# A change to a kernel

A Trainium2 kernel in Tile. Each change is traced through the code before it is run; then its result is given, and at the end why.

## The inputs

From the reference program:

~~~python
D_MODEL = 1024
BATCH = 1
SEQ = 256
DEPTH = 2
GRID_W = 64
NA_HEADS = 8
NA_HEAD_DIM = 64
NA_WIDTH = NA_HEADS * NA_HEAD_DIM
NA_KH = 8
NA_KW = 16
NA_QB = 16
NA_KB = NA_QB + NA_KW
NA_NCB = GRID_W // NA_QB
HY_WIDTH = D_MODEL - NA_WIDTH
D_MIX = NA_WIDTH + HY_WIDTH
SHORT_CONV = 3
FILTER_EMB = 33
FILTER_ORDER = 64
DECAY_TARGET = 1e-2
FAST_DECAY_PCT = 0.3
SLOW_DECAY_PCT = 1.5
MAX_DECAY = math.log(DECAY_TARGET) / FAST_DECAY_PCT
MIN_DECAY = math.log(DECAY_TARGET) / SLOW_DECAY_PCT
D_FF = 2816
PLE_DIM = 256
EPS = 1e-6
kernel_name = 'hybrid_na_hyena_macaron_block'
_drawn_inputs = setup_inputs
def setup_inputs(seed: int = 0) -> dict:
    key = jax.random.key(seed)
    ks = iter(jax.random.split(key, 40))
    def nrm(shape, scale):
        return jax.random.normal(next(ks), shape, jnp.float32) * scale
    def gain(shape):
        return 1.0 + nrm(shape, 0.02)
    D = DEPTH
    return {
        'x': nrm((BATCH, SEQ, D_MODEL), 1.0),
        'p': nrm((DEPTH, BATCH, SEQ, PLE_DIM), 1.0),
        'g_ffa': gain((D, D_MODEL)),
        'w_ffa_gate': nrm((D, D_MODEL, D_FF), D_MODEL ** -0.5),
        'w_ffa_up': nrm((D, D_MODEL, D_FF), D_MODEL ** -0.5),
        'w_ffa_down': nrm((D, D_FF, D_MODEL), D_FF ** -0.5),
        'g_mix': gain((D, D_MODEL)),
        'w_in': nrm((D, D_MODEL, 3 * NA_WIDTH + 3 * HY_WIDTH), D_MODEL ** -0.5),
        'na_rpb': nrm((D, NA_HEADS, 2 * NA_KH - 1, 2 * NA_KW - 1), 0.02),
        'w_sc': nrm((D, SHORT_CONV, 3 * HY_WIDTH), SHORT_CONV ** -0.5),
        'b_sc': nrm((D, 3 * HY_WIDTH), 0.02),
        'w_f1': nrm((D, FILTER_EMB, FILTER_ORDER), FILTER_EMB ** -0.5),
        'b_f1': nrm((D, FILTER_ORDER), 0.02),
        'w_f2': nrm((D, FILTER_ORDER, FILTER_ORDER), FILTER_ORDER ** -0.5),
        'b_f2': nrm((D, FILTER_ORDER), 0.02),
        'w_f3': nrm((D, FILTER_ORDER, FILTER_ORDER), FILTER_ORDER ** -0.5),
        'b_f3': nrm((D, FILTER_ORDER), 0.02),
        'w_f4': nrm((D, FILTER_ORDER, 2 * HY_WIDTH), FILTER_ORDER ** -0.5),
        'filt_freq': gain((D, FILTER_ORDER)),
        'hy_bias': nrm((D, HY_WIDTH), 1.0),
        'g_out': gain((D, D_MIX)),
        'w_out': nrm((D, D_MIX, D_MODEL), D_MIX ** -0.5),
        'g_ffb': gain((D, D_MODEL)),
        'w_ffb_gate': nrm((D, D_MODEL, D_FF), D_MODEL ** -0.5),
        'w_ffb_up': nrm((D, D_MODEL, D_FF), D_MODEL ** -0.5),
        'w_ffb_down': nrm((D, D_FF, D_MODEL), D_FF ** -0.5),
        'g_ple': gain((D, D_MODEL)),
        'w_ple_gate': nrm((D, D_MODEL, D_MODEL), D_MODEL ** -0.5),
        'w_ple_proj': nrm((D, PLE_DIM, D_MODEL), PLE_DIM ** -0.5),
        'g_final': gain((D_MODEL,)),
    }
def setup_inputs(seed=0):
    import zlib
    import numpy as np
    out = dict(_drawn_inputs(seed))
    spreads = {}
    factors = {'g_ffa': 3.857,
     'na_rpb': 5.227,
     'b_f1': 8.0,
     'b_f2': 8.0,
     'b_f3': 8.0,
     'filt_freq': 8.0,
     'g_out': 9.646,
     'g_ffb': 7.36,
     'g_ple': 64.0,
     'g_final': 8.604}
    for name, (base, spread) in spreads.items():
        noise = np.random.default_rng([zlib.crc32(name.encode()), seed]).standard_normal(out[name].shape)
        drawn = base * np.exp(spread * noise) if base else spread * noise
        out[name] = __import__('jax').numpy.asarray(drawn.astype(out[name].dtype))
    for name, factor in factors.items():
        out[name] = (out[name] * factor).astype(out[name].dtype)
    return out
~~~

## The kernel

This version passes the check below. Lines that stand in the diff are not repeated here, as marked.

~~~python
import math
from contextlib import ExitStack
import numpy as np
import concourse.bass as bass
import concourse.tile as tile
from concourse import mybir
from concourse.masks import make_identity
from concourse._compat import with_exitstack
F32 = mybir.dt.float32
F32R = mybir.dt.float32r
I32 = mybir.dt.int32
AF = mybir.ActivationFunctionType
ALU = mybir.AluOpType
AX = mybir.AxisListType
P = 128
T = 256
D = 1024
DEPTH = 2
KD = D // P
DFF = 2816
NF = DFF // P
NH = 8
# ... lines 23 to 28 stand in the diff
PIECES = 2 * NF + 2 * 11 + 12 + 4 + 4 + 1
INV2PI = float(np.float32(1.0 / (2.0 * math.pi)))
MAGIC = 12582912.0
C1 = 6.28125
C2 = float(np.float32(round((2.0 * math.pi - C1) * 2**20) / 2**20))
C3 = float(np.float32(2.0 * math.pi - C1 - C2))
PI_LO = 3.1415925
@with_exitstack
def hybrid_trunk(ctx: ExitStack, tc: tile.TileContext, w, xT, pT, rpb, small, wf, zT, dft, idft, decay, out):
    nc = tc.nc
# ... lines 39 to 51 stand in the diff
        return f"{s}{uid[0]}"
    def bank():
        return psp.tile([P, 512], F32, tag="ps", name=nm("ps"))
    def t2(dt=F32, s="t"):
        return k2.tile([P, 512], dt, tag="k2", name=nm(s))
    def t1(dt=F32, s="s"):
        return k1.tile([P, T], dt, tag="k1", name=nm(s))
    def v2(ap):
        return ap.rearrange("p (a b) -> p a b", a=2)
    def f(ap):
        return ap.bitcast(F32)
    def mm3(o, lh, ll, rh, rl, start, stop):
        PE.matmul(o, lh, rh, start=start, stop=False)
        PE.matmul(o, lh, rl, start=False, stop=False)
        PE.matmul(o, ll, rh, start=False, stop=stop)
    def split(src, h, l):
# ... lines 68 to 112 stand in the diff
        def next(self):
            if self.at % 16 == 0:
                self.cur = piece()
            h, l = self.cur[self.at % 16 // HALF]
# ... lines 117 to 194 stand in the diff
            V.tensor_mul(a, s, gu[:, T:])
# ... lines 196 to 203 stand in the diff
            for k in range(NF):
                wh, wl = ws.next()
# ... lines 206 to 247 stand in the diff
            a = t1()
            V.tensor_scalar(a, ps, col(i, C_BF + n), col(i, C_FREQ), op0=ALU.add, op1=ALU.mult)
            q = t1()
            V.tensor_scalar(q, a, INV2PI, MAGIC, op0=ALU.mult, op1=ALU.add)
            V.tensor_scalar(q, q, -MAGIC, None, op0=ALU.add)
            for cc in (C1, C2, C3):
                V.scalar_tensor_tensor(a, q, -cc, a, op0=ALU.mult, op1=ALU.add)
            V.tensor_scalar(a, a, PI_LO, -PI_LO, op0=ALU.min, op1=ALU.max)
            y = t1()
# ... lines 257 to 313 stand in the diff
            for k in range(4):
                c = 4 * half + k
                h, l = got[k // 2]
                h = h[:, (k % 2) * 4 : (k % 2) * 4 + 4].rearrange("p a b -> p (a b)")
                l = l[:, (k % 2) * 4 : (k % 2) * 4 + 4].rearrange("p a b -> p (a b)")
# ... lines 319 to 349 stand in the diff
            split(q[:, T:], kh, kl)
            qh, ql = t2(F32R), t2(F32R)
            G.memset(f(qh), 0.0)
            G.memset(f(ql), 0.0)
            for par in range(2):
                rs, cs = slice(64 * par, 64 * par + 64), slice(T * par, T * par + T)
                split(q[rs, :T], qh[rs, cs], ql[rs, cs])
# ... lines 357 to 371 stand in the diff
                mm3(b[:, tt * T : (tt + 1) * T], qh[:, qs], ql[:, qs], kh, kl, True, True)
            s = t2()
            V.scalar_tensor_tensor(v2(s), v2(b), 0.125, bias, op0=ALU.mult, op1=ALU.add)
            mx = sp.tile([P, 2], F32, tag="mx", name=nm("mx"))
            V.tensor_reduce(mx, v2(s), axis=AX.X, op=ALU.max, negate=True)
            e = t2()
            su = sp.tile([P, 2], F32, tag="su", name=nm("su"))
            for tt in range(2):
                cs = slice(tt * T, (tt + 1) * T)
                S.activation(e[:, cs], s[:, cs], AF.Exp, bias=mx[:, tt : tt + 1], accum_out=su[:, tt : tt + 1])
            ri = sp.tile([P, 2], F32, tag="ri", name=nm("ri"))
# ... lines 383 to 389 stand in the diff
            for kt in range(2):
                for tt in range(2):
                    PE.transpose(
                        b[:, kt * T + tt * P : kt * T + (tt + 1) * P],
                        e[:, tt * T + kt * P : tt * T + (kt + 1) * P],
                        ident,
                    )
            h, l = t2(F32R), t2(F32R)
# ... lines 398 to 404 stand in the diff
            for par in range(2):
                for kt in range(2):
                    cs = slice((pair % 2) * 256 + par * P, (pair % 2) * 256 + (par + 1) * P)
                    ks = slice(kt * T, (kt + 1) * T)
# ... lines 409 to 435 stand in the diff
                    y[:, : T - 1], uu[:, 1:], col(i, C_SC + 24 + ch), y[:, : T - 1], op0=ALU.mult, op1=ALU.add
# ... lines 437 to 478 stand in the diff
            for m in (a, 2 + a):
                b = bank()
                for tt in range(2):
# ... lines 482 to 511 stand in the diff
            for n, m in enumerate((0, 2, 1, 3)):
                cs = slice(c * P, (c + 1) * P)
                mm3(ps, yf[m][0][:, cs], yf[m][1][:, cs], idft_h[:, m], idft_l[:, m], n == 0, n == 3)
# ... lines 515 to 523 stand in the diff
        ph, pl = t2(F32R), t2(F32R)
        split(pr, ph, pl)
        wp = Tiles()
        pps = []
        for c in range(0, KD, 2):
            b = bank()
            for j in range(2):
                for k in range(2):
                    wh, wl = wp.next()
                    ks = slice(k * T, (k + 1) * T)
                    mm3(b[:, j * T : (j + 1) * T], wh, wl, ph[:, ks], pl[:, ks], k == 0, k == 1)
# ... lines 535 to 548 stand in the diff
            S.activation(s, g, AF.Sigmoid)
# ... lines 550 to 572 stand in the diff
        nc.sync.dma_start(out[c], o)
# ... lines 574 to 596 stand in the diff
    fw = (fb[None, :] * wv[:, None]).astype(np.float32)
    zT = np.zeros((P, T), np.float32)
    zT[:33] = np.concatenate([tl[:, None], np.cos(fw), -np.sin(fw)], axis=1).T
    deltas = np.abs(np.linspace(math.log(1e-2) / 1.5, math.log(1e-2) / 0.3, HY, dtype=np.float32))
# ... lines 601 to 613 stand in the diff
def _weights(a):
    out = np.empty((DEPTH * PIECES * 16, P, P), np.float32)
    at = 0
    def put(t):
        nonlocal at
        t = t.reshape(-1, P, P)
        out[at : at + len(t)] = t
        at += len(t)
    def swiglu(i, s):
        g, u = _tiles(a[f"w_ff{s}_gate"][i]), _tiles(a[f"w_ff{s}_up"][i])
        put(np.stack([g, u], axis=1))
        put(_tiles(a[f"w_ff{s}_down"][i]))
    for i in range(DEPTH):
# ... lines 627 to 634 stand in the diff
        put(wo[:, 4:])
        swiglu(i, "b")
        put(_tiles(a["w_ple_proj"][i]))
        put(_tiles(a["w_ple_gate"][i]))
    assert at == len(out)
    return np.ascontiguousarray(out.reshape(-1, 16, P, P).transpose(0, 2, 1, 3)).reshape(-1, P, 16 * P)
def _layout(a):
    small = np.zeros((P, DEPTH * NCOL + 8), np.float32)
    def cols(v):
        return v.reshape(-1, P).T
    for i in range(DEPTH):
        b = i * NCOL
        for c, name in ((C_FFA, "g_ffa"), (C_MIX, "g_mix"), (C_OUT, "g_out"), (C_FFB, "g_ffb"), (C_PLE, "g_ple")):
            small[:, b + c : b + c + 8] = cols(a[name][i])
        for j in range(3):
            small[:, b + C_SC + 12 * j : b + C_SC + 12 * (j + 1)] = cols(a["w_sc"][i, j])
        small[:, b + C_BSC : b + C_BSC + 12] = cols(a["b_sc"][i])
        small[:, b + C_HYB : b + C_HYB + 4] = cols(a["hy_bias"][i])
        for j, name in enumerate(("b_f1", "b_f2", "b_f3", "filt_freq")):
            small[:64, b + C_BF + j] = a[name][i]
    small[:, DEPTH * NCOL :] = cols(a["g_final"])
    wf = np.zeros((DEPTH, P, 3 * P + 2 * HY), np.float32)
    for i in range(DEPTH):
        wf[i, :33, 0:64] = a["w_f1"][i]
        wf[i, :64, P : P + 64] = a["w_f2"][i]
        wf[i, :64, 2 * P : 2 * P + 64] = a["w_f3"][i]
# ... lines 661 to 667 stand in the diff
        "xT": a["x"][0].T.reshape(KD, P, T),
        "pT": a["p"][:, 0].transpose(0, 2, 1),
        "rpb": rpb,
        "small": small,
        "wf": wf,
        "zT": zT,
        "dft": dft,
        "idft": idft,
        "decay": decay,
    }
def kernel(**inputs):
    import concourse.bacc as bacc
    from concourse.bass_utils import run_bass_kernel_spmd
    arrays = {k: np.ascontiguousarray(v) for k, v in _layout({k: np.asarray(v) for k, v in inputs.items()}).items()}
    nc = bacc.Bacc("TRN2", target_bir_lowering=False, num_devices=1)
    args = [
        nc.dram_tensor(f"in_{k}", list(v.shape), mybir.dt.from_np(v.dtype), kind="ExternalInput").ap()
        for k, v in arrays.items()
    ]
    args.append(nc.dram_tensor("out_T", [KD, P, T], F32, kind="ExternalOutput").ap())
    with tile.TileContext(nc) as tc:
        hybrid_trunk(tc, *args)
    r = run_bass_kernel_spmd(nc, [{f"in_{k}": v for k, v in arrays.items()}], core_ids=[0])
    return np.ascontiguousarray(r.results[0]["out_T"].reshape(D, T).T).reshape(1, T, D)
~~~

## The check

Each version is built for the chip and then run in the instruction-level simulator with its race detector on. The run must end, and the outputs must be finite and agree with the reference within bounds. A version can fail by a data race, a semaphore race, a deadlock, NaN or inf, wrong values, a read of memory that it has not written, or a refusal by the build. The simulator fills memory that was never written with NaN and refuses most reads of bytes that still belong to an earlier tile. Tile gives a tile its slot at its first write; tiles of one tag take their slots in the order in which the code first writes them, while other ready work may be reordered; a deadlock over slots is found when the kernel is built.

## Change 1, to the kernel above

~~~diff
--- before.py
+++ after.py
@@ -23,6 +23,7 @@
 HY = 512
 EPS = 1e-6
 HALF = 8
+ORDERED = set()
 C_FFA, C_MIX, C_OUT, C_FFB, C_PLE = 0, 8, 16, 24, 32
 C_SC, C_BSC, C_HYB, C_BF, C_FREQ = 40, 76, 88, 92, 95
 NCOL = 96
@@ -39,13 +40,15 @@
     V, S, G, PE = nc.vector, nc.scalar, nc.gpsimd, nc.tensor
     cp = ctx.enter_context(tc.tile_pool(name="const", bufs=1))
     rawp = ctx.enter_context(tc.tile_pool(name="raw", bufs=3))
-    whp = ctx.enter_context(tc.tile_pool(name="wh", bufs=5))
-    wlp = ctx.enter_context(tc.tile_pool(name="wl", bufs=5))
-    k2 = ctx.enter_context(tc.tile_pool(name="k2", bufs=28))
-    k1 = ctx.enter_context(tc.tile_pool(name="k1", bufs=16))
+    whp = ctx.enter_context(tc.tile_pool(name="wh", bufs=6))
+    wlp = ctx.enter_context(tc.tile_pool(name="wl", bufs=6))
+    k2 = ctx.enter_context(tc.tile_pool(name="k2", bufs=36))
+    k1 = ctx.enter_context(tc.tile_pool(name="k1", bufs=18))
     sp = ctx.enter_context(tc.tile_pool(name="small", bufs=8))
     bp = ctx.enter_context(tc.tile_pool(name="bias", bufs=2))
     psp = ctx.enter_context(tc.tile_pool(name="ps", bufs=8, space=bass.MemoryType.PSUM))
+    if ORDERED:
+        ctx.enter_context(tc.manual_schedule(engines=ORDERED))
     uid = [0]
     def nm(s):
         uid[0] += 1
@@ -68,45 +71,59 @@
         S.copy(h, src)
         V.tensor_sub(l, src, f(h))
     sm = cp.tile([P, DEPTH * NCOL + 8], F32, name="sm")
-    nc.sync.dma_start(sm, small)
     x = [cp.tile([P, T], F32, name=f"x{c}") for c in range(KD)]
-    for c in range(KD):
-        nc.sync.dma_start(x[c], xT[c])
     def col(i, c):
         return sm[:, i * NCOL + c : i * NCOL + c + 1]
-    ident = cp.tile([P, P], F32, name="ident")
-    make_identity(nc, ident)
     onesf = cp.tile([P, P], F32, name="onesf")
     V.memset(onesf, 1.0)
     ones = cp.tile([P, P], F32R, name="ones")
     V.tensor_copy(ones, onesf)
-    xgh = [cp.tile([P, T], F32R, name=f"xgh{c}") for c in range(KD)]
-    xgl = [cp.tile([P, T], F32R, name=f"xgl{c}") for c in range(KD)]
+    warm = sp.tile([P, 2], F32, tag="warm", name="warm")
+    S.activation(warm, onesf[:, 0:2], AF.Silu)
+    ident = cp.tile([P, P], F32, name="ident")
+    make_identity(nc, ident)
     rb = cp.tile([P, T], F32, name="rb")
     acc = cp.tile([P, T], F32, name="acc")
     dft_h = cp.tile([P, 2, 512], F32R, name="dft_h")
     dft_l = cp.tile([P, 2, 512], F32R, name="dft_l")
     idft_h = cp.tile([P, 4, T], F32R, name="idft_h")
     idft_l = cp.tile([P, 4, T], F32R, name="idft_l")
-    spec = [[cp.tile([P, 512], F32, name=f"spec{i}_{m}") for m in range(5)] for i in range(DEPTH)]
+    spec = [cp.tile([P, 512], F32, name=f"spec{m}") for m in range(4)]
     class Stream:
         n = 0
-    def piece():
+        halves = 0
+        pool_every = 0
+    def low(l, src, h):
+        Stream.halves += 1
+        e = G if Stream.pool_every and Stream.halves % Stream.pool_every == 0 else V
+        e.tensor_sub(l, src, f(h))
+    def load():
         raw = rawp.tile([P, 16, P], F32, tag="raw", name=nm("raw"))
         src = w[Stream.n].rearrange("p (a b) -> p a b", b=P)
-        if Stream.n < 2:
+        if Stream.n == 0:
+            nc.sync.dma_start(sm, small)
+            for q in range(4):
+                nc.sync.dma_start(raw[:, 4 * q : 4 * q + 4], src[:, 4 * q : 4 * q + 4])
+                for c in ((0, 1, 2), (3, 4, 5, 6, 7), (), ())[q]:
+                    nc.sync.dma_start(x[c], xT[c])
+        elif Stream.n == 1:
             nc.sync.dma_start(raw[:, :HALF], src[:, :HALF])
             nc.sync.dma_start(raw[:, HALF:], src[:, HALF:])
         else:
             nc.sync.dma_start(raw, src)
         Stream.n += 1
-        got = []
-        for hf in range(2):
-            h = whp.tile([P, HALF, P], F32R, tag="wh", name=nm("wh"))
-            l = wlp.tile([P, HALF, P], F32R, tag="wl", name=nm("wl"))
-            split(raw[:, hf * HALF : (hf + 1) * HALF], h, l)
-            got.append((h, l))
-        return got
+        return raw
+    def parted(raw, hf, step):
+        h = whp.tile([P, HALF, P], F32R, tag="wh", name=nm("wh"))
+        l = wlp.tile([P, HALF, P], F32R, tag="wl", name=nm("wl"))
+        for a in range(0, HALF, step):
+            src = raw[:, hf * HALF + a : hf * HALF + a + step]
+            S.copy(h[:, a : a + step], src)
+            low(l[:, a : a + step], src, h[:, a : a + step])
+        return h, l
+    def piece():
+        raw = ahead.pop() if ahead else load()
+        return [parted(raw, hf, 4 if Stream.n == 1 else HALF) for hf in range(2)]
     class Tiles:
         def __init__(self):
             self.at, self.cur = 0, None
@@ -117,78 +134,87 @@
             j = self.at % HALF
             self.at += 1
             return h[:, j], l[:, j]
-    def square_into(dst, src, first):
-        if first:
-            G.tensor_mul(dst, src, src)
+    sumsq = []
+    scaled = []
+    def inputs():
+        xs = list(scaled)
+        scaled.clear()
+        return [t[:, :T] for t in xs], [t[:, T:] for t in xs]
+    def square_into(c):
+        if c == 0:
+            G.tensor_mul(acc, x[0], x[0])
+            sumsq.clear()
+            return
+        q = t1(s="q")
+        S.activation(q, x[c], AF.Square)
+        if c < KD - 1:
+            G.tensor_add(acc, acc, q)
         else:
-            q = t1(s="q")
-            S.activation(q, src, AF.Square)
-            G.tensor_add(dst, dst, q)
+            sumsq.extend([acc, q])
     def prep(i, cg, c):
         g = col(i, cg + c)
-        S.activation(xgh[c], x[c], AF.Copy, scale=g)
-        V.scalar_tensor_tensor(xgl[c], x[c], g, f(xgh[c]), op0=ALU.mult, op1=ALU.subtract)
-        square_into(acc, x[c], c == 0)
-    def rsqrt(dst, v, tmp):
-        b = tmp(I32)
+        hl = t2(F32R, "xg")
+        S.activation(hl[:, :T], x[c], AF.Copy, scale=g)
+        V.scalar_tensor_tensor(hl[:, T:], x[c], g, f(hl[:, :T]), op0=ALU.mult, op1=ALU.subtract)
+        scaled.append(hl)
+        square_into(c)
+    def rsqrt(v):
+        def tmp(dt=F32):
+            return sp.tile([P, 2], dt, tag="rt", name=nm("rt"), bufs=12)
+        b, y, hv = tmp(I32), tmp(I32), tmp()
         V.tensor_scalar(b, v.bitcast(I32), 1, None, op0=ALU.logical_shift_right)
-        y = tmp(I32)
         V.tensor_scalar(y, b, -1.0, float(0x5F3759DF), op0=ALU.mult, op1=ALU.add)
+        V.tensor_scalar(hv, v, -0.5, None, op0=ALU.mult)
         y = y.bitcast(F32)
-        hv = tmp(F32)
-        V.tensor_scalar(hv, v, -0.5, None, op0=ALU.mult)
         for it in range(3):
-            q = tmp(F32)
+            q, r, o = tmp(), tmp(), tmp()
             V.tensor_tensor(q, y, y, op=ALU.mult)
-            r = tmp(F32)
             V.tensor_tensor(r, q, hv, op=ALU.mult)
-            o = dst if it == 2 else tmp(F32)
             V.scalar_tensor_tensor(o, r, 1.5, y, op0=ALU.add, op1=ALU.mult)
             y = o
-    def sums(a):
-        ah, al = t1(F32R), t1(F32R)
-        split(a, ah, al)
-        return ah, al
-    def rstd(dst, a, n, want_col=False):
-        ah, al = sums(a)
-        ps = bank()
-        PE.matmul(ps[:, :T], ones, ah, start=True, stop=False)
-        PE.matmul(ps[:, :T], ones, al, start=False, stop=True)
-        v = t1()
-        V.tensor_scalar(v, ps[:, :T], 1.0 / n, EPS, op0=ALU.mult, op1=ALU.add)
-        rsqrt(dst, v, lambda dt: t1(dt))
-        if want_col:
-            pc = bank()
-            rc = sp.tile([P, 4], F32, tag="rc", name=nm("rc"))
-            for tt in range(2):
-                o = pc[:, 2 * tt : 2 * tt + 2]
-                PE.matmul(o, ah[:, tt * P : (tt + 1) * P], ones[:, 0:2], start=True, stop=False)
-                PE.matmul(o, al[:, tt * P : (tt + 1) * P], ones[:, 0:2], start=False, stop=True)
-            vc = sp.tile([P, 4], F32, tag="vc", name=nm("vc"))
-            V.tensor_scalar(vc, pc[:, :4], 1.0 / n, EPS, op0=ALU.mult, op1=ALU.add)
-            rsqrt(rc, vc, lambda dt: sp.tile([P, 4], dt, tag="rt", name=nm("rt"), bufs=12))
-            return rc
+        return y
+    def stat(parts, n):
+        pc = bank()
+        for tt in range(2):
+            for j, a in enumerate(parts):
+                PE.matmul(
+                    pc[:, tt : tt + 1],
+                    a[:, tt * P : (tt + 1) * P],
+                    onesf[:, 0:1],
+                    start=j == 0,
+                    stop=j == len(parts) - 1,
+                )
+        v = sp.tile([P, 2], F32, tag="v", name=nm("v"))
+        V.tensor_scalar(v, pc[:, :2], 1.0 / n, EPS, op0=ALU.mult, op1=ALU.add)
+        r = rsqrt(v)
+        rh = sp.tile([P, 2], F32R, tag="rh", name=nm("rh"))
+        rl = sp.tile([P, 2], F32, tag="rl", name=nm("rl"))
+        V.tensor_copy(rh, r)
+        V.tensor_sub(rl, r, f(rh))
+        dh, dl = t1(F32R), t1(F32R)
+        for tt in range(2):
+            ts = slice(tt * P, (tt + 1) * P)
+            V.tensor_scalar(dh[:, ts], ident, f(rh[:, tt : tt + 1]), None, op0=ALU.mult)
+            S.activation(dl[:, ts], ident, AF.Copy, scale=rl[:, tt : tt + 1])
+        return r, dh, dl
+    def spread(dst, st):
+        ps = bank()[:, :T]
+        PE.matmul(ps, ones, st[1], start=True, stop=False)
+        PE.matmul(ps, ones, st[2], start=False, stop=True)
+        S.copy(dst, ps)
     def rb2():
         return rb.unsqueeze(1).to_broadcast([P, 2, T])
-    def ffn(i, cg_next, i_next):
+    def ffn(i, cg_next, i_next, aside):
         act = []
+        xgh, xgl = inputs()
         ws = Tiles()
-        for ff in range(NF):
-            if ff < 2:
-                pg, pu = bank()[:, :T], bank()[:, :T]
-            else:
-                b = bank()
-                pg, pu = b[:, :T], b[:, T:]
-            for o in (pg, pu):
-                for c in range(KD):
-                    wh, wl = ws.next()
-                    mm3(o, wh, wl, xgh[c], xgl[c], c == 0, c == KD - 1)
+        def gated(pg, pu, joint):
             gu = t2(s="gu")
-            if ff < 2:
+            if joint is None:
                 V.tensor_mul(gu[:, :T], pg, rb)
                 V.tensor_mul(gu[:, T:], pu, rb)
             else:
-                V.tensor_tensor(v2(gu), v2(b), rb2(), op=ALU.mult)
+                V.tensor_tensor(v2(gu), v2(joint), rb2(), op=ALU.mult)
             s = t1()
             S.activation(s, gu[:, :T], AF.Silu)
             a = t1()
@@ -196,8 +222,31 @@
             hl = t2(F32R, "act")
             split(a, hl[:, :T], hl[:, T:])
             act.append(hl)
-            if ff in at_ffn.get(i, {}):
-                at_ffn[i][ff]()
+            next(aside, None)
+        heads = [bank()[:, :T] for _ in range(4)]
+        late = []
+        for o in heads:
+            for c in range(KD):
+                wh, wl = ws.next()
+                if c < KD - 1:
+                    mm3(o, wh, wl, xgh[c], xgl[c], c == 0, False)
+                else:
+                    late.append((wh, wl))
+        for o, (wh, wl) in zip(heads, late):
+            mm3(o, wh, wl, xgh[KD - 1], xgl[KD - 1], False, True)
+        st = stat(sumsq, D)
+        for ff in range(2, NF):
+            b = bank()
+            for o in (b[:, :T], b[:, T:]):
+                for c in range(KD):
+                    wh, wl = ws.next()
+                    mm3(o, wh, wl, xgh[c], xgl[c], c == 0, c == KD - 1)
+                if st:
+                    spread(rb, st)
+                    st = None
+                    gated(heads[0], heads[1], None)
+                    gated(heads[2], heads[3], None)
+            gated(None, None, b)
         ws = Tiles()
         for c in range(KD):
             ps = bank()[:, :T]
@@ -206,42 +255,18 @@
                 mm3(ps, wh, wl, act[k][:, :T], act[k][:, T:], k == 0, k == NF - 1)
             V.scalar_tensor_tensor(x[c], ps, 0.5, x[c], op0=ALU.mult, op1=ALU.add)
             prep(i_next, cg_next, c)
-        rstd_next[0] = True
-    rstd_next = [False]
-    at_ffn = {}
-    fstate = {}
-    def filter_consts():
-        zr, zh, zl = t1(), t1(F32R), t1(F32R)
+            next(aside, None)
+    def filter_steps(i):
+        zr, r = t1(), t2()
         nc.sync.dma_start(zr, zT)
+        nc.sync.dma_start(r[:, : 3 * P], wf[i, :, : 3 * P])
+        yield
+        zh, zl = t1(F32R), t1(F32R)
         split(zr, zh, zl)
-        fstate["z"] = (zh, zl)
-        for tt in range(2):
-            r = t2()
-            nc.sync.dma_start(r, dft[tt, :, :512])
-            split(r, dft_h[:, tt], dft_l[:, tt])
-        ex = []
-        for tt in range(2):
-            r, h, l = t2(), t2(F32R), t2(F32R)
-            nc.sync.dma_start(r[:, :T], dft[tt, :, 512:])
-            split(r[:, :T], h[:, :T], l[:, :T])
-            ex.append((h, l))
-        fstate["ex"] = ex
-        for m in range(2):
-            r = t2()
-            nc.sync.dma_start(v2(r), idft[2 * m : 2 * m + 2].rearrange("m p t -> p m t"))
-            split(v2(r), idft_h[:, 2 * m : 2 * m + 2], idft_l[:, 2 * m : 2 * m + 2])
-        dec = []
-        for tt in range(2):
-            r = t2(s="dec")
-            nc.sync.dma_start(r, decay[tt])
-            dec.append(r)
-        fstate["dec"] = dec
-    def filter_layer(i):
-        r = t2()
-        nc.sync.dma_start(r[:, : 3 * P], wf[i, :, : 3 * P])
         wh, wl = t2(F32R), t2(F32R)
         split(r[:, : 3 * P], wh[:, : 3 * P], wl[:, : 3 * P])
-        h, l = fstate["z"]
+        h, l = zh, zl
+        yield
         for n in range(3):
             ps = bank()[:, :T]
             mm3(ps, wh[:, n * P : (n + 1) * P], wl[:, n * P : (n + 1) * P], h, l, True, True)
@@ -257,57 +282,86 @@
             S.activation(y, a, AF.Sin)
             h, l = t1(F32R), t1(F32R)
             split(y, h, l)
+            if n == 0 and i == 0:
+                fr = []
+                for tt in range(2):
+                    r = t2()
+                    nc.sync.dma_start(r, dft[tt])
+                    fr.append(r)
+            if n == 1 and i == 0:
+                for tt in range(2):
+                    split(fr[tt], dft_h[:, tt], dft_l[:, tt])
+            if n == 1:
+                w4r, dec = [], []
+                for d in range(2):
+                    r = t2()
+                    nc.sync.dma_start(r, wf[i, :, 3 * P + 512 * d : 3 * P + 512 * (d + 1)])
+                    w4r.append(r)
+                    r = t2(s="dec")
+                    nc.sync.dma_start(r, decay[d])
+                    dec.append(r)
+            yield
         w4 = []
-        for d in range(2):
-            r, a, b = t2(), t2(F32R), t2(F32R)
-            nc.sync.dma_start(r, wf[i, :, 3 * P + 512 * d : 3 * P + 512 * (d + 1)])
+        for r in w4r:
+            a, b = t2(F32R), t2(F32R)
             split(r, a, b)
             w4.append((a, b))
+        yield
         parts = []
+        total = bank()
         for tt in range(2):
             fb = []
             for d in range(2):
                 ps = bank()
                 mm3(ps, h[:, tt * P : (tt + 1) * P], l[:, tt * P : (tt + 1) * P], *w4[d], True, True)
                 q = t2()
-                V.tensor_mul(q, ps, fstate["dec"][tt])
+                V.tensor_mul(q, ps, dec[tt])
                 fb.append(q)
             if tt == 0:
                 V.tensor_add(fb[0][0:1], fb[0][0:1], fb[1][0:1])
                 V.memset(fb[1][0:1], 0.0)
             e, o = t2(), t2()
-            V.tensor_add(e, fb[0], fb[1])
-            V.tensor_sub(o, fb[0], fb[1])
+            G.tensor_add(e, fb[0], fb[1])
+            G.tensor_sub(o, fb[0], fb[1])
+            yield
             eh, el, oh, ol = t2(F32R), t2(F32R), t2(F32R), t2(F32R)
             split(e, eh, el)
             split(o, oh, ol)
             parts.append((eh, el, oh, ol))
-            q0, q1 = t2(), t2()
-            S.activation(q0, e, AF.Abs)
-            S.activation(q1, o, AF.Abs)
-            m = t2()
-            V.tensor_max(m, q0, q1)
+            S.activation(e, e, AF.Abs)
+            S.activation(o, o, AF.Abs)
+            V.tensor_max(e, e, o)
             mh, ml = t2(F32R), t2(F32R)
-            split(m, mh, ml)
-            if tt == 0:
-                ps1 = bank()
-            PE.matmul(ps1, ones, mh, start=tt == 0, stop=False)
-            PE.matmul(ps1, ones, ml, start=False, stop=tt == 1)
+            split(e, mh, ml)
+            yield
+            PE.matmul(total, ones, mh, start=tt == 0, stop=False)
+            PE.matmul(total, ones, ml, start=False, stop=tt == 1)
         rn = t2()
-        V.reciprocal(rn, ps1)
-        for m in range(5):
+        V.reciprocal(rn, total)
+        for m in range(4):
             ps = bank()
             for tt in range(2):
-                eh, el, oh, ol = parts[tt]
-                if m in (0, 1, 3):
-                    lh, ll = dft_h[:, tt, m * P : (m + 1) * P], dft_l[:, tt, m * P : (m + 1) * P]
-                else:
-                    j = 0 if m == 4 else P
-                    lh, ll = (a[:, j : j + P] for a in fstate["ex"][tt])
-                rh, rl = (oh, ol) if m in (2, 3) else (eh, el)
+                lh, ll = dft_h[:, tt, m * P : (m + 1) * P], dft_l[:, tt, m * P : (m + 1) * P]
+                rh, rl = parts[tt][2 * (m // 2) : 2 * (m // 2) + 2]
                 mm3(ps, lh, ll, rh, rl, tt == 0, tt == 1)
-            V.tensor_mul(spec[i][m], ps, rn)
+            V.tensor_mul(spec[m], ps, rn)
+            yield
+        if i == 0:
+            for m in range(2):
+                r = t2()
+                nc.sync.dma_start(v2(r), idft[2 * m : 2 * m + 2].rearrange("m p t -> p m t"))
+                yield
+                split(v2(r), idft_h[:, 2 * m : 2 * m + 2], idft_l[:, 2 * m : 2 * m + 2])
     def mixer(i):
+        xgh, xgl = inputs()
+        ws = Tiles()
+        def columns():
+            b = bank()
+            for o in (b[:, :T], b[:, T:]):
+                for c in range(KD):
+                    wh, wl = ws.next()
+                    mm3(o, wh, wl, xgh[c], xgl[c], c == 0, c == KD - 1)
+            return b
         vps = [bank(), bank()]
         for half in range(2):
             got = piece()
@@ -319,31 +373,25 @@
                 for tt in range(2):
                     ts = slice(tt * P, (tt + 1) * P)
                     mm3(vps[tt], xgh[c][:, ts], xgl[c][:, ts], h, l, c == 0, c == KD - 1)
-        rc = rstd(rb, acc, D, True)
         vh, vl = [], []
-        for tt in range(2):
-            vf = t2()
-            V.tensor_scalar(vf, vps[tt], rc[:, 2 * tt : 2 * tt + 1], None, op0=ALU.mult)
-            vh.append([])
-            vl.append([])
-            for pp in range(2):
-                h, l = t2(F32R, "vh"), t2(F32R, "vl")
-                G.memset(f(h), 0.0)
-                G.memset(f(l), 0.0)
-                src = vf[:, pp * 256 : (pp + 1) * 256].rearrange("p (a b c) -> p a b c", a=2, b=2)
-                hv, lv = v2(h), v2(l)
-                for par in range(2):
-                    cs = slice(par * 192, par * 192 + 64)
-                    split(src[:, :, par], hv[:, :, cs], lv[:, :, cs])
-                vh[tt].append(h)
-                vl[tt].append(l)
-        ws = Tiles()
-        def qk():
-            b = bank()
-            for o in (b[:, :T], b[:, T:]):
-                for c in range(KD):
-                    wh, wl = ws.next()
-                    mm3(o, wh, wl, xgh[c], xgl[c], c == 0, c == KD - 1)
+        def values(rc):
+            for tt in range(2):
+                vf = t2()
+                V.tensor_scalar(vf, vps[tt], rc[:, tt : tt + 1], None, op0=ALU.mult)
+                vh.append([])
+                vl.append([])
+                for pp in range(2):
+                    h, l = t2(F32R, "vh"), t2(F32R, "vl")
+                    G.memset(f(h), 0.0)
+                    G.memset(f(l), 0.0)
+                    src = vf[:, pp * 256 : (pp + 1) * 256].rearrange("p (a b c) -> p a b c", a=2, b=2)
+                    hv, lv = v2(h), v2(l)
+                    for par in range(2):
+                        cs = slice(par * 192, par * 192 + 64)
+                        split(src[:, :, par], hv[:, :, cs], lv[:, :, cs])
+                    vh[tt].append(h)
+                    vl[tt].append(l)
+        def qk(b):
             q = t2()
             V.tensor_tensor(v2(q), v2(b), rb2(), op=ALU.mult)
             kh, kl = t1(F32R), t1(F32R)
@@ -357,15 +405,8 @@
             return qh, ql, kh, kl
         def softmax(pair, par, st):
             qh, ql, kh, kl = st
-            h = 2 * pair + par
             bias = bp.tile([P, 2, T], F32, tag="bias", name=nm("bias"))
-            for tt in range(2):
-                for rr in range(2):
-                    r = 2 * tt + rr
-                    nc.sync.dma_start(
-                        bias[64 * rr : 64 * rr + 64, tt].rearrange("p (a b) -> p a b", a=4),
-                        rpb[i, :, h, 3 - r : 7 - r],
-                    )
+            nc.sync.dma_start(bias, rpb[i, 2 * pair + par])
             b = bank()
             for tt in range(2):
                 qs = slice(T * par + tt * P, T * par + (tt + 1) * P)
@@ -383,7 +424,7 @@
             V.reciprocal(ri, su)
             for tt in range(2):
                 cs = slice(tt * T, (tt + 1) * T)
-                V.tensor_scalar(e[:, cs], e[:, cs], ri[:, tt : tt + 1], None, op0=ALU.mult)
+                S.activation(e[:, cs], e[:, cs], AF.Copy, scale=ri[:, tt : tt + 1])
             return e
         def transposed(e):
             b = bank()
@@ -398,7 +439,7 @@
             split(b, h, l)
             return h, l
         nacc = t1(s="nacc")
-        yna = []
+        yna, yhy = [], []
         def attend(pair, pts):
             ps = bank()[:, :T]
             n = 0
@@ -409,27 +450,28 @@
                     ph, pl = pts[par]
                     mm3(ps, vh[kt][pair // 2][:, cs], vl[kt][pair // 2][:, cs], ph[:, ks], pl[:, ks], n == 0, n == 3)
                     n += 1
-            head_norm(ps, nacc, pair == 0, pair, yna)
-        def head_norm(src, ac, first, c, into):
+            return head_norm(ps, nacc, pair, yna)
+        def head_norm(src, ac, c, into):
             hl = t2(F32R, "y")
             g = col(i, C_OUT + c + (4 if into is yhy else 0))
             S.activation(hl[:, :T], src, AF.Copy, scale=g)
             V.scalar_tensor_tensor(hl[:, T:], src, g, f(hl[:, :T]), op0=ALU.mult, op1=ALU.subtract)
             into.append(hl)
-            if first:
+            if c == 0:
                 S.activation(ac, src, AF.Square)
             else:
                 q = t1()
                 S.activation(q, src, AF.Square)
-                G.tensor_add(ac, ac, q)
-        def conv(b, n, chans):
+                if c < 3:
+                    G.tensor_add(ac, ac, q)
+            return [ac, q] if c == 3 else None
+        def conv(b, chans):
             u = t2()
-            if n == 2:
-                V.tensor_tensor(v2(u), v2(b), rb2(), op=ALU.mult)
+            V.tensor_tensor(v2(u), v2(b), rb2(), op=ALU.mult)
             res = []
             for j, ch in enumerate(chans):
                 uu = u[:, j * T : (j + 1) * T]
-                y = t1()
+                y = t1(s="cv")
                 S.activation(y, uu, AF.Identity, scale=col(i, C_SC + 12 + ch), bias=col(i, C_BSC + ch))
                 V.scalar_tensor_tensor(y[:, 1:], uu[:, : T - 1], col(i, C_SC + ch), y[:, 1:], op0=ALU.mult, op1=ALU.add)
                 V.scalar_tensor_tensor(
@@ -437,42 +479,39 @@
                 )
                 res.append(y)
             return res
-        def hyena_in(chans):
-            b = bank()
-            for o in (b[:, :T], b[:, T:]):
-                for c in range(KD):
-                    wh, wl = ws.next()
-                    mm3(o, wh, wl, xgh[c], xgl[c], c == 0, c == KD - 1)
-            return conv(b, 2, chans)
-        yhy = []
         u = []
-        def gated(c):
-            hv, x1 = hyena_in((8 + c, 4 + c))
+        def gated(c, b):
+            hv, x1 = conv(b, (8 + c, 4 + c))
             t = t1(s="u")
             G.tensor_mul(t, hv, x1)
             u.append(t)
-        st = [qk()]
-        es = {}
+        x0 = []
+        st = stat(sumsq, D)
+        b = columns()
+        spread(rb, st)
+        heads = qk(b)
+        gated(0, columns())
+        values(st[0])
         for pair in range(4):
+            es = [softmax(pair, par, heads) for par in range(2)]
             if pair < 3:
-                st.append(qk())
-            es[pair] = [softmax(pair, par, st[pair]) for par in range(2)]
-            if pair:
-                attend(pair - 1, [transposed(e) for e in es.pop(pair - 1)])
-        gated(0)
-        attend(3, [transposed(e) for e in es.pop(3)])
-        rna, rhy = t1(s="rna"), t1(s="rhy")
-        rstd(rna, nacc, HY)
-        for c in range(1, 4):
-            gated(c)
-        uT = []
-        for tt in range(2):
-            b = bank()
-            for c in range(4):
-                PE.transpose(b[:, c * P : (c + 1) * P], u[c][:, tt * P : (tt + 1) * P], ident)
-            h, l = t2(F32R), t2(F32R)
-            split(b, h, l)
-            uT.append((h, l))
+                heads = qk(columns())
+            else:
+                x0 += conv(columns(), (0, 1))
+            pts = [transposed(e) for e in es]
+            if pair < 3:
+                gated(pair + 1, columns())
+            else:
+                uT = []
+                for tt in range(2):
+                    b = bank()
+                    for c in range(4):
+                        PE.transpose(b[:, c * P : (c + 1) * P], u[c][:, tt * P : (tt + 1) * P], ident)
+                    h, l = t2(F32R), t2(F32R)
+                    split(b, h, l)
+                    uT.append((h, l))
+                x0 += conv(columns(), (2, 3))
+            nparts = attend(pair, pts)
         yf = [None] * 4
         for a in range(2):
             ps = []
@@ -482,30 +521,33 @@
                     cs = slice(m * P, (m + 1) * P)
                     mm3(b, dft_h[:, tt, cs], dft_l[:, tt, cs], *uT[tt], tt == 0, tt == 1)
                 ps.append(b)
-            kre, kim = spec[i][a], spec[i][2 + a]
-            kre2 = spec[i][4] if a == 0 else kre
-            for m, (k0, k1_, op) in ((a, (kre, kim, ALU.subtract)), (2 + a, (kim, kre2, ALU.add))):
+            if a == 0:
+                st = stat(nparts, HY)
+            kre, kim = spec[a], spec[2 + a]
+            for m, (k0, k1_, op) in ((a, (kre, kim, ALU.subtract)), (2 + a, (kim, kre, ALU.add))):
                 p0, p1 = t2(), t2()
                 V.tensor_mul(p0, ps[0], k0)
                 V.tensor_mul(p1, ps[1], k1_)
-                V.tensor_tensor(p0, p0, p1, op=op)
+                G.tensor_tensor(p0, p0, p1, op=op)
                 h, l = t2(F32R), t2(F32R)
                 split(p0, h, l)
                 yf[m] = (h, l)
-        x0 = hyena_in((0, 1)) + hyena_in((2, 3))
-        def project(parts, r, last):
-            wo = Tiles()
-            for c in range(KD):
+        rna, rhy = t1(s="rna"), t1(s="rhy")
+        spread(rna, st)
+        def project(wo, chunks, parts, r, last):
+            for c in chunks:
                 ps = bank()[:, :T]
                 for k in range(4):
                     wh, wl = wo.next()
                     mm3(ps, wh, wl, parts[k][:, :T], parts[k][:, T:], k == 0, k == 3)
-                t = t1()
-                V.tensor_mul(t, ps, r)
-                V.tensor_add(x[c], x[c], t)
-                if last:
-                    prep(i, C_FFB, c)
-        project(yna, rna, False)
+                yield c, ps
+        def add(c, ps, r, e):
+            t = t1()
+            V.tensor_mul(t, ps, r)
+            e.tensor_add(x[c], x[c], t)
+        wo = Tiles()
+        for c, ps in project(wo, range(6), yna, rna, False):
+            add(c, ps, rna, G)
         hacc = t1(s="hacc")
         for c in range(4):
             ps = bank()[:, :T]
@@ -515,9 +557,22 @@
             y = t1()
             V.scalar_tensor_tensor(y, u[c], col(i, C_HYB + c), ps, op0=ALU.mult, op1=ALU.add)
             V.tensor_mul(y, y, x0[c])
-            head_norm(y, hacc, c == 0, c, yhy)
-        rstd(rhy, hacc, HY)
-        project(yhy, rhy, True)
+            hparts = head_norm(y, hacc, c, yhy)
+        for c, ps in project(wo, range(6, 8), yna, rna, False):
+            add(c, ps, rna, G)
+        wo = Tiles()
+        wait = []
+        for c, ps in project(wo, range(8), yhy, rhy, True):
+            wait.append((c, ps))
+            if c == 1:
+                st = stat(hparts, HY)
+            if c == 3:
+                spread(rhy, st)
+            if c >= 3:
+                for cc, pp in wait:
+                    add(cc, pp, rhy, V)
+                    prep(i, C_FFB, cc)
+                wait = []
     def ple(i, last):
         pr = t2()
         nc.sync.dma_start(v2(pr), pT[i].rearrange("(a p) t -> p a t", p=P))
@@ -535,14 +590,10 @@
             t = t2()
             S.copy(t, b)
             pps.append(t)
+        xgh, xgl = inputs()
         ws = Tiles()
-        for c in range(KD):
-            ps = bank()[:, :T]
-            for k in range(KD):
-                wh, wl = ws.next()
-                mm3(ps, wh, wl, xgh[k], xgl[k], k == 0, k == KD - 1)
-            if c == 0:
-                rstd(rb, acc, D)
+        st = stat(sumsq, D)
+        def update(c, ps):
             g = t1()
             V.tensor_mul(g, ps, rb)
             s = t1()
@@ -550,23 +601,40 @@
             V.tensor_mul(s, s, pps[c // 2][:, (c % 2) * T : (c % 2 + 1) * T])
             V.tensor_add(x[c], x[c], s)
             if last:
-                square_into(acc, x[c], c == 0)
+                square_into(c)
+            else:
+                prep(i + 1, C_FFA, c)
+        wait = []
+        for c in range(KD):
+            ps = bank()[:, :T]
+            for k in range(KD):
+                wh, wl = ws.next()
+                mm3(ps, wh, wl, xgh[k], xgl[k], k == 0, k == KD - 1)
+            wait.append((c, ps))
+            if c == 0:
+                spread(rb, st)
+            if c >= 1:
+                for cc in wait:
+                    update(*cc)
+                wait = []
+    aside = filter_steps(0)
+    ahead = [load()]
     for c in range(KD):
         prep(0, C_FFA, c)
     for i in range(DEPTH):
-        rstd(rb, acc, D)
-        if i == 0:
-            at_ffn[0] = {3: filter_consts, 4: lambda: filter_layer(0), 10: lambda: filter_layer(1)}
-        ffn(i, C_MIX, i)
-        at_ffn.clear()
+        Stream.pool_every = 0
+        ffn(i, C_MIX, i, aside)
+        for _ in aside:
+            pass
+        Stream.pool_every = 3
         mixer(i)
-        rstd(rb, acc, D)
-        ffn(i, C_PLE, i)
+        Stream.pool_every = 0
+        ffn(i, C_PLE, i, iter(()))
         ple(i, i == DEPTH - 1)
         if i < DEPTH - 1:
-            for c in range(KD):
-                prep(i + 1, C_FFA, c)
-    rstd(rb, acc, D)
+            aside = filter_steps(i + 1)
+    st = stat(sumsq, D)
+    spread(rb, st)
     for c in range(KD):
         o = t1(s="o")
         V.scalar_tensor_tensor(o, x[c], sm[:, DEPTH * NCOL + c : DEPTH * NCOL + c + 1], rb, op0=ALU.mult, op1=ALU.mult)
@@ -574,23 +642,10 @@
     assert Stream.n == DEPTH * PIECES
 def _constants():
     n = 2 * T
-    t = np.arange(T, dtype=np.float64)
-    fr = np.arange(T + 1, dtype=np.float64)
-    ang = 2.0 * np.pi * np.outer(t, fr) / n
+    ang = 2.0 * np.pi * (np.outer(np.arange(T), 2 * np.arange(T) + 1) % (2 * n)) / (2 * n)
     re, im = np.cos(ang), -np.sin(ang)
-    im_n = im[:, :T].copy()
-    im_n[:, 0] = re[:, T]
-    im_z = im[:, :P].copy()
-    im_z[:, 0] = 0.0
-    re_n = re[:, :P].copy()
-    re_n[:, 0] = re[:, T]
-    dft = np.concatenate([re[:, :T], im_n, re_n, im_z], axis=1).reshape(2, P, 768).astype(np.float32)
-    wt = np.full(T, 2.0)
-    wt[0] = 1.0
-    back_re = wt[:, None] * re[:, :T].T / n
-    back_im = 2.0 * im[:, :T].T / n
-    back_im[0] = re[:, T] / n
-    idft = np.concatenate([back_re, back_im], axis=0).reshape(4, P, T).astype(np.float32)
+    dft = np.concatenate([re, im], axis=1).reshape(2, P, 512).astype(np.float32)
+    idft = (np.concatenate([re.T, im.T], axis=0) * (2.0 / n)).reshape(4, P, T).astype(np.float32)
     tl = np.linspace(0.0, 1.0, T, dtype=np.float32)
     wv = (np.float32(2.0 * math.pi) * np.arange(T, dtype=np.float32) / np.float32(T)).astype(np.float32)
     fb = np.linspace(1e-4, 15.0, 16, dtype=np.float32)
@@ -601,13 +656,11 @@
     decay = np.exp(-tl[:, None] * deltas[None, :]).astype(np.float32).reshape(2, P, HY)
     return dft, idft, zT, decay
 def _rpb_index():
-    qc = np.arange(64)[:, None, None]
-    dr = np.arange(-3, 4)[None, :, None]
-    kc = np.arange(64)[None, None, :]
-    lo = np.clip(qc - 8, 0, 48)
-    ok = (kc >= lo) & (kc < lo + 16) & (dr == dr)
-    at = (dr + 7) * 31 + np.clip(kc - qc + 15, 0, 30)
-    return np.where(ok, at, 15 * 31)
+    r, c = np.arange(T) // 64, np.arange(T) % 64
+    lo = np.clip(c - 8, 0, 48)[:, None]
+    ok = (c[None] >= lo) & (c[None] < lo + 16)
+    at = (r[None] - r[:, None] + 7) * 31 + np.clip(c[None] - c[:, None] + 15, 0, 30)
+    return np.where(ok, at, 15 * 31).reshape(2, P, T).transpose(1, 0, 2)
 def _tiles(wm):
     k, m = wm.shape
     return wm.reshape(k // P, P, m // P, P).transpose(2, 0, 1, 3)
@@ -627,8 +680,11 @@
         swiglu(i, "a")
         win = _tiles(a["w_in"][i])
         put(win[8:12].transpose(1, 0, 2, 3))
-        put(np.stack([win[0:4], win[4:8]], axis=1))
-        put(np.stack([win[20:24], win[16:20]], axis=1))
+        for j in range(4):
+            put(win[j])
+            put(win[4 + j])
+            put(win[20 + j])
+            put(win[16 + j])
         put(win[12:16])
         wo = _tiles(a["w_out"][i])
         put(wo[:, :4])
@@ -661,7 +717,7 @@
         wf[i, :64, 3 * P :] = a["w_f4"][i]
     padded = np.full((DEPTH, NH, 15 * 31 + 1), -1e30, np.float32)
     padded[:, :, :-1] = a["na_rpb"].reshape(DEPTH, NH, 15 * 31)
-    rpb = padded[:, :, _rpb_index()].transpose(0, 2, 1, 3, 4)
+    rpb = padded[:, :, _rpb_index()]
     dft, idft, zT, decay = _constants()
     return {
         "w": _weights(a),
~~~

### Trace

1. Hunks in order.
- `ORDERED = set()`, with a guarded `manual_schedule`.
- Pools: wh and wl 5 to 6, k2 28 to 36, k1 16 to 18. Const tiles `xgh`, `xgl` go and `spec` shrinks from 10 tiles to 4. A `warm` tile is added.
- `load`, `parted`, `piece` and `ahead` replace the old loader; `sm` and `x` are now loaded inside `load`.
- `prep` puts scaled inputs in k2 tiles. `stat` and `spread` replace `rstd`.
- `ffn` gains four head banks, a `late` list and the generator `aside`.
- The filter becomes `filter_steps`.
- `mixer` is reordered, as is the weight packing. `ple` delays its updates.
- The DFT moves to odd half-frequencies; the bias table is laid out in full.

2. `if ORDERED:` tests an empty set that no printed line fills, so the branch never runs.

3. Space, in bytes per partition. Const: sm 800, x 8192, ident, onesf and ones 1536, rb and acc 2048, the dft and idft tiles 16384, spec 8192, giving 37152. Raw 24576, wh and wl 49152, k2 73728, k1 18432, bias 4096. Small tags at 32 bytes: seven tags of 8 plus rt of 12 give 2176. The total is 209312, against about 208 KiB usable on the Trainium skill's SBUF page. The old total by the same sum is 210848, so the new one is smaller.

4. Does anything read `sm`, `x` or `ahead` too early? `ahead = [load()]` runs before `prep(0, C_FFA, c)`. That load has `Stream.n == 0`, issues `sm`, four quarters of `raw`, and x 0..2 then 3..7: all eight. `piece()` pops it while `Stream.n == 1`, so step 4 covers 0:4 and 4:8 of each half. Every byte of `h` and `l` is written.

5. Head loop. Four heads of 8 tiles are 32 tiles, or four wh halves. `late` keeps tile 7 of each half, so four of six slots stay live. The next piece takes two. The late matmuls need only `xgh[7]` and banks already open, so they release without a later slot. Each head has its own bank, so another head's start flag cannot clear its bits.

6. `stat`: `pc[:, tt : tt + 1]` takes F32 operands, stationary [128,128] and moving [128,1]. Column 0's group ends before column 1's start; that start clears bits, not data, as the Trainium skill's PSUM page states. The result is sum over k of a[k, tt*128+m], with tokens on partitions. `dh` is ident times rh, and `ones` against it gives rh[n] on all partitions; `dl` adds the remainder. `spread` covers all 256 columns. `rsqrt` writes 12 rt tiles; the returned last one is read in `values(st[0])` before another `stat`.

7. Can `acc` or the last `q` change before `stat`? In ffn, `stat(sumsq, D)` precedes the down loop's `prep`. In mixer it precedes the first attention work, and in ple it precedes every `update`. `sumsq.clear()` happens only at c == 0 of a later series. The final ple pass refills it through `square_into(c)`. `inputs()` copies the list before `scaled` grows again, so ple's new tiles do not mix with the ones being read.

8. k2 slots in the first ffn, where a deadlock is plausible. Call k of `aside` comes with k act tiles and 8 xg tiles live.
- Call 1: r, 10. Call 4: wh, wl and four raw or decay tiles, 18.
- Call 6: six filter tiles stay plus two raw being split, 22. Call 7: dec 2, w4 4, q 2, e and o, 25.
- Call 8: dec 1, w4 4, e, o and six new, 29.
- Call 9: mh and ml can go once the `total` matmuls run, leaving dec 1, w4 4, parts 4, q 2, e and o: 8+9+13 = 30.
- Call 10: 8+10+12 = 30. Call 14: 8+14+5 = 27, with `gu` 28.
- Calls 15 to 17 hold at most one `r`. At ff 21: 8+22+1 = 31. Down phase: 22 act plus 8 new xg, 30.
All fit in 36. The generator ends at call 17 of 30, and `for _ in aside` would drain any rest, so `spec` is complete before mixer.

9. Banks. `total` is first written at call 9 and read by the reciprocal at call 11; the others there are transient. Mixer start: vps 2, pc, b, spread and one columns bank, six. Last projection: four waiting, plus `stat` and `spread`, six. Both are within 8.

10. Mixer k2 at pair 3: xg 8, v 8, yna 3, pts 4, uT 4, u 1, total 28. Afterwards yna 4, uT 4, yf 8 and two products. k1: u 4, x0 4, nacc and its q, dh and dl, and rna are 13; later hacc, y and q replace nacc, its q and the diagonals. All under 18.

11. Weight order. After the V blocks the host puts win[j], win[4+j], win[20+j], win[16+j]. The kernel takes `qk(b)` from the first columns, then `gated(0, columns())` with chans 8 and 4, which are blocks 20 and 16. Pair 0 takes q and k for pair 1, then `gated(1, ...)`; pair 2 takes index 3. Pair 3 takes blocks 12, 13, then 14, 15, matching `win[12:16]`. `project` shares one `wo` across `range(6)` and `range(6, 8)`: 24 plus 8 tiles, exactly two pieces, with no other piece opened between.

12. Transform. The angle is 2π·t(k+½)/512, k 0..255. Products at odd frequencies give a convolution modulo 512 with a sign on wrap. Kernel support -255..255 on inputs 0..255 gives indices -255..510; none lands on 0..255 after a shift of 512. Real spectrum is cosine on e, imaginary is -sine on o: `parts[tt][2 * (m // 2) : ...]` selects these. Multiplication gives kre·re − kim·im and kim·re + kre·im. The inverse uses re and im with 2/n, and with no DC or Nyquist term no special weights are needed. The DMA `dft[tt]` is [128,512], matching r. One shared `spec` is overwritten in ffn 1, after mixer 0's reads, which Tile orders.

13. Bias. The index has shape (128, 2, 256), so `rpb[i, head]` matches `bias`. Row difference key minus query plus 7, and the column term, equal the old slices `3 - r : 7 - r` for r 0..3.

14. Operand legality. New gpsimd work (`low`, e and o, p0, the x additions) touches SBUF only. `S.copy(dst, ps)` and the `V.tensor_mul` calls read PSUM. `S.activation(e, e, AF.Abs)` follows the split that reads `e`; max(|e|,|o|) is still taken from both. `warm` is written after `onesf` and never read. In `head_norm`, `q` exists whenever c is 3, so `[ac, q]` is defined; c == 3 is not added into `ac`, and `stat` sums both.

15. Weighing: no fault survives. The riskiest new access is the k2 rotation with xg, act and filter tiles together, closed by `tile_pool(name="k2", bufs=36)` against a peak near 32. Next is the N = 1 F32 matmul in `stat`, for which the Trainium skill gives no forbidding rule; `onesf` and `acc` are both F32. The forecast is a pass, with residual risk in builder rules and tolerance.

Verdict before the run: it passes the check (chance of passing: 88 in 100).

### Result

The version passed the check.

## Why change 1 passed

A near version read memory that it had not written, or went out of bounds:

~~~text
RuntimeError: Attempt to read data for sbuf tensor x0_83 (id: 7) accessed memory that's uninitialized
~~~

From that version to this one:

~~~diff
--- before.py
+++ after.py
@@ -123,7 +123,6 @@
         return h, l
     def piece():
-        first = Stream.n == 0
-        raw = load()
-        return [parted(raw, hf, 4 if first else HALF) for hf in range(2)]
+        raw = ahead.pop() if ahead else load()
+        return [parted(raw, hf, 4 if Stream.n == 1 else HALF) for hf in range(2)]
     class Tiles:
         def __init__(self):
@@ -620,4 +619,5 @@
                 wait = []
     aside = filter_steps(0)
+    ahead = [load()]
     for c in range(KD):
         prep(0, C_FFA, c)
~~~

Every load of `x` and `sm` now sits in the `Stream.n == 0` branch of `load()`. The easiest break is therefore the start of the program: `prep(0, C_FFA, c)` reads `x[c]`, and `col(i, cg + c)` from `sm`, before `ffn` asks for its first weight piece.

`ahead = [load()]` stands before that loop. It emits the DMA of `sm` and, between the four weight quarters, those of x 0..2 and x 3..7, so all eight tiles have a writer ahead of `prep` and Tile adds the waits.

`raw = ahead.pop() if ahead else load()` then uses that same tile, so the piece is neither loaded twice nor skipped. `Stream.n == 1` still marks it as the first.

The near version called `load()` only inside `piece()`, in `ffn`, after all eight `prep` calls. Its message names `x0_83`, the tile that `prep` reads first. The message does not print the instruction; likely it is the `AF.Copy` activation or the `G.tensor_mul(acc, x[0], x[0])` of c = 0.

The deciding rule comes from the message and the check: an engine's ordinary read of an SBUF tile with no earlier write, as of `x0` here, is refused. Code order fixes which comes first, since Tile tracks dependences on writes already traced.

The trace in hindsight. The forecast was right. Step 4 decided it: it asked whether anything reads `sm` or `x` too early and closed that with `ahead = [load()]` before `prep`. Step 15 ranked the k2 rotation as riskiest instead, yet the near failure was at the preload. Recounted: 209312 and 210848 bytes, 12 rt tiles, 30 calls with the generator ending at 17, a k2 peak of 31, 28 k2 and 13 k1 tiles in the mixer. Step 9 left out the `ffn` start: four heads, `pc`, `b` and the spread bank, seven of eight. The pass settles slots, tolerance and the N = 1 F32 matmul for the build and the simulator; the chip is not run.

To carry over. When input loads move into a lazily called loader, find the first call of that loader and check that it comes before every read of each tile it fills, not only the weight tile it returns.
